# Chain scheduler wait handling, mixer weight-stream order, and ordering between attention heads

A Trainium2 kernel in Tile, reviewed for correctness before it was run.

## The reference

~~~python
import math
import jax, jax.numpy as jnp
from jax import lax
import numpy as np
D_MODEL = 1024
BATCH = 1
SEQ = 256
DEPTH = 2
CHUNK = 64
Q_BLOCK = 128
D_RNN = 1024
N_RNN_BLOCKS = 8
RNN_BLOCK = D_RNN // N_RNN_BLOCKS
CONV_WIDTH = 4
LRU_C = 8.0
N_HEADS = 16
HEAD_DIM = 64
D_ATTN = N_HEADS * HEAD_DIM
D_FF = 2816
EPS = 1e-6
N_BRANCH = 2
OFF_LRU_X = 0
OFF_LRU_G = OFF_LRU_X + D_RNN
OFF_Q = OFF_LRU_G + D_RNN
OFF_K = OFF_Q + D_ATTN
OFF_V = OFF_K + D_ATTN
OFF_F = OFF_V + D_ATTN
OFF_GATE = OFF_F + N_HEADS
D_IN = OFF_GATE + N_BRANCH * D_MODEL
kernel_name = "hybrid_rglru_fox_macaron_encoder"
def rms_norm(x, g):
    xf = x.astype(jnp.float32)
    y = xf * lax.rsqrt(jnp.mean(xf * xf, axis=-1, keepdims=True) + EPS)
    return (y * g.astype(jnp.float32)).astype(x.dtype)
def swiglu_ffn(h, w_up, w_down):
    gate, up = jnp.split(h @ w_up, 2, axis=-1)
    return (jax.nn.silu(gate) * up) @ w_down
def causal_depthwise_conv(x, w, b):
    y = lax.conv_general_dilated(
        x, w[:, None, :].astype(x.dtype), window_strides=(1,),
        padding=[(CONV_WIDTH - 1, 0)],
        dimension_numbers=("NWC", "WIO", "NWC"),
        feature_group_count=x.shape[-1])
    return y + b
def rg_lru(x, w_a, b_a, w_x, b_x, lam):
    bsz, seq, _ = x.shape
    xb = x.reshape(bsz, seq, N_RNN_BLOCKS, RNN_BLOCK)
    r = jax.nn.sigmoid((jnp.einsum("bsnc,ncd->bsnd", xb, w_a).reshape(bsz, seq, D_RNN) + b_a).astype(jnp.float32))
    i = jax.nn.sigmoid((jnp.einsum("bsnc,ncd->bsnd", xb, w_x).reshape(bsz, seq, D_RNN) + b_x).astype(jnp.float32))
    log_a = -LRU_C * r * jax.nn.softplus(-lam.astype(jnp.float32))
    a = jnp.exp(log_a)
    u = jnp.sqrt(-jnp.expm1(2.0 * log_a)) * (i * x.astype(jnp.float32))
    def combine(left, right):
        a_l, b_l = left
        a_r, b_r = right
        return a_l * a_r, a_r * b_l + b_r
    _, h = lax.associative_scan(combine, (a, u), axis=1)
    return h.astype(x.dtype)
def forgetting_attention(q, k, v, f_logit, g_q, g_k):
    bsz, seq = q.shape[0], q.shape[1]
    qn = rms_norm(q, g_q).transpose(0, 2, 1, 3)
    kn = rms_norm(k, g_k).transpose(0, 2, 1, 3)
    vh = v.transpose(0, 2, 1, 3)
    cum = jnp.cumsum(jax.nn.log_sigmoid(f_logit.astype(jnp.float32)), axis=1).transpose(0, 2, 1)
    scale = HEAD_DIM ** -0.5
    outs = []
    for blk in range(seq // Q_BLOCK):
        q0 = blk * Q_BLOCK
        q1 = q0 + Q_BLOCK
        s = jnp.einsum("bhqd,bhkd->bhqk", qn[:, :, q0:q1], kn[:, :, :q1]).astype(jnp.float32) * scale
        s = s + cum[:, :, q0:q1, None] - cum[:, :, None, :q1]
        mask = jnp.arange(q0, q1)[:, None] >= jnp.arange(q1)[None, :]
        s = jnp.where(mask, s, -jnp.inf)
        p = jax.nn.softmax(s, axis=-1)
        outs.append(jnp.einsum("bhqk,bhkd->bhqd", p.astype(vh.dtype), vh[:, :, :q1]))
    o = jnp.concatenate(outs, axis=2)
    return o.transpose(0, 2, 1, 3).reshape(bsz, seq, D_ATTN)
def setup_inputs(seed: int = 0) -> dict:
    key = jax.random.key(seed)
    ks = jax.random.split(key, 24)
    L, D, F = DEPTH, D_MODEL, D_FF
    nrm = lambda k, shape, fan_in: jax.random.normal(k, shape, jnp.float32) * (fan_in ** -0.5)
    gain = lambda k, shape: 1.0 + 0.02 * jax.random.normal(k, shape, jnp.float32)
    small = lambda k, shape: 0.01 * jax.random.normal(k, shape, jnp.float32)
    u = jax.random.uniform(ks[13], (L, D_RNN), jnp.float32, 0.9, 0.999)
    a0 = u ** (1.0 / LRU_C)
    lam = jnp.log(a0) - jnp.log1p(-a0)
    return {
        "x": jax.random.normal(ks[0], (BATCH, SEQ, D), jnp.float32),
        "g_ffn1": gain(ks[1], (L, D)),
        "w_up1": nrm(ks[2], (L, D, 2 * F), D),
        "w_down1": nrm(ks[3], (L, F, D), F),
        "g_mix": gain(ks[4], (L, D)),
        "w_in": nrm(ks[5], (L, D, D_IN), D),
        "b_gate": small(ks[6], (L, N_BRANCH * D)),
        "conv_w": nrm(ks[7], (L, CONV_WIDTH, D_RNN), CONV_WIDTH),
        "conv_b": small(ks[8], (L, D_RNN)),
        "w_a": nrm(ks[9], (L, N_RNN_BLOCKS, RNN_BLOCK, RNN_BLOCK), RNN_BLOCK),
        "b_a": small(ks[10], (L, D_RNN)),
        "w_x": nrm(ks[11], (L, N_RNN_BLOCKS, RNN_BLOCK, RNN_BLOCK), RNN_BLOCK),
        "b_x": small(ks[12], (L, D_RNN)),
        "lam": lam,
        "g_q": gain(ks[14], (L, HEAD_DIM)),
        "g_k": gain(ks[15], (L, HEAD_DIM)),
        "b_forget": jax.random.uniform(ks[16], (L, N_HEADS), jnp.float32, 1.0, 6.0),
        "w_lru_out": nrm(ks[17], (L, D_RNN, D), D_RNN),
        "w_attn_out": nrm(ks[18], (L, D_ATTN, D), D_ATTN),
        "w_o": nrm(ks[19], (L, D, D), D),
        "g_ffn2": gain(ks[20], (L, D)),
        "w_up2": nrm(ks[21], (L, D, 2 * F), D),
        "w_down2": nrm(ks[22], (L, F, D), F),
    }
def reference(x, g_ffn1, w_up1, w_down1, g_mix, w_in, b_gate, conv_w, conv_b,
              w_a, b_a, w_x, b_x, lam, g_q, g_k, b_forget, w_lru_out, w_attn_out,
              w_o, g_ffn2, w_up2, w_down2):
    bsz, seq, _ = x.shape
    assert seq % CHUNK == 0 and seq % Q_BLOCK == 0
    for l in range(DEPTH):
        x = x + 0.5 * swiglu_ffn(rms_norm(x, g_ffn1[l]), w_up1[l], w_down1[l])
        h = rms_norm(x, g_mix[l])
        z = h @ w_in[l]
        z_lx = z[..., OFF_LRU_X:OFF_LRU_G]
        z_lg = z[..., OFF_LRU_G:OFF_Q]
        q = z[..., OFF_Q:OFF_K].reshape(bsz, seq, N_HEADS, HEAD_DIM)
        k = z[..., OFF_K:OFF_V].reshape(bsz, seq, N_HEADS, HEAD_DIM)
        v = z[..., OFF_V:OFF_F].reshape(bsz, seq, N_HEADS, HEAD_DIM)
        f_logit = z[..., OFF_F:OFF_GATE] + b_forget[l]
        gates = jax.nn.sigmoid(z[..., OFF_GATE:] + b_gate[l])
        gate_lru, gate_attn = jnp.split(gates, N_BRANCH, axis=-1)
        xr = causal_depthwise_conv(z_lx, conv_w[l], conv_b[l])
        hr = rg_lru(xr, w_a[l], b_a[l], w_x[l], b_x[l], lam[l])
        y_lru = (jax.nn.gelu(z_lg) * hr) @ w_lru_out[l]
        o = forgetting_attention(q, k, v, f_logit, g_q[l], g_k[l])
        y_attn = o @ w_attn_out[l]
        m = gate_lru * y_lru + gate_attn * y_attn
        x = x + m @ w_o[l]
        x = x + 0.5 * swiglu_ffn(rms_norm(x, g_ffn2[l]), w_up2[l], w_down2[l])
    return x
_drawn_inputs = setup_inputs
def setup_inputs(seed=0):
    import zlib
    import numpy as np
    out = dict(_drawn_inputs(seed))
    spreads = {}
    factors = {'g_ffn1': 4.358,
     'g_mix': 5.119,
     'b_gate': 8.0,
     'conv_b': 2.969,
     'b_a': 8.0,
     'b_x': 8.0,
     'g_q': 8.0,
     'g_k': 8.0,
     'g_ffn2': 5.22}
    for name, (base, spread) in spreads.items():
        noise = np.random.default_rng([zlib.crc32(name.encode()), seed]).standard_normal(out[name].shape)
        drawn = base * np.exp(spread * noise) if base else spread * noise
        out[name] = __import__('jax').numpy.asarray(drawn.astype(out[name].dtype))
    for name, factor in factors.items():
        out[name] = (out[name] * factor).astype(out[name].dtype)
    return out
~~~

## The kernel before

This version gave wrong values:

~~~text
output 0 (1, 256, 1024): relative error 1.216e+00 (under 2e-2 is asked for); farthest at (0, 153, 626): -56.900230407714844 for 80.68824768066406
~~~

Parts that the change does not touch are left out, as marked.

~~~python
from contextlib import ExitStack
import concourse.bass as bass
import concourse.tile as tile
from concourse import mybir
from concourse._compat import with_exitstack
from concourse.masks import make_identity
F32 = mybir.dt.float32
F32R = mybir.dt.float32r
AF = mybir.ActivationFunctionType
ALU = mybir.AluOpType
AX = mybir.AxisListType
P = 128
D = 1024
KD = D // P
T = 256
NT = T // P
L = 2
FF = 2816
H = 16
DH = 64
EPS = 1e-6
OFF_LX, OFF_LG, OFF_Q, OFF_K, OFF_V, OFF_F = 0, 1024, 2048, 3072, 4096, 5120
OFF_GA = OFF_F + H
OFF_GB = OFF_GA + D
BIG = 1e30
FMAX = 3.0e38
RING = 7
RAW = 3
NSLOT = 12
NNAT = 4
NTMP = 3
NLIVE = 2
LEAD = 3
SLACK = 1.5
IDLE = 1.0
HSTEP = 2.5
DEBUG = True
class Chain:
    def __init__(self, gen, ready, eng, bg):
        self.gen, self.ready, self.eng, self.bg = gen, ready, eng, bg
        self.over = False
        self.wait = None
class Rec:
    def __init__(self):
        self.user, self.free = None, False
class Sched:
    def __init__(self):
        self.t = {"p": 0.0, "a": 0.0, "d": 0.0, "g": 0.0}
        self.chains = []
        self.cur = None
        self.split = None
    @property
    def now(self):
        return self.t["p"]
    def use(self, eng, cost, dep=0.0):
        self.t[eng] = max(self.t[eng], dep, self.now) + cost
        return self.t[eng]
    def busy(self, eng):
        return self.t[eng] - self.now
    def add(self, gen, ready=0.0, eng="p", bg=False):
        c = Chain(gen, ready, eng, bg)
        self.chains.append(c)
        return c
    def step(self, c, force=False):
        up, self.cur = self.cur, c
        c.wait = None
        try:
            r = next(c.gen)
            if isinstance(r, tuple):
                c.ready, c.eng = r
            else:
                c.wait = r
                if force:
                    self.need(r)
        except StopIteration:
            c.over = True
            self.chains.remove(c)
        self.cur = up
    def may(self, c):
        if c.wait is not None:
            if not c.wait.over:
                return False
            c.ready = self.now
        if c.eng == "p":
            return c.ready <= self.now
        if c.bg and self.busy(c.eng) > SLACK:
            return False
        return c.ready <= max(self.now, self.t[c.eng]) + 0.05
    def hook(self):
        self.split(LEAD, None)
        for bg in (False, True):
            for c in list(self.chains):
                n = 0
                while c.bg == bg and not c.over and n < 6 and self.may(c):
                    self.step(c)
                    n += 1
        self.split(RING + 1, IDLE)
    def need(self, c):
        while not c.over:
            if c.wait is None:
                self.t["p"] = max(self.now, c.ready if c.eng == "p" else 0.0)
            self.step(c, True)
    def claim(self, ring, n):
        if len(ring) >= n:
            old = ring.pop(0)
            while not old.free:
                assert old.user is not None and old.user is not self.cur
                self.step(old.user, True)
        r = Rec()
        r.user = self.cur
        ring.append(r)
        return r
def act_c(n, ap=0):
    return 0.19 + 0.00083 * n + 0.09 * ap
def dve_c(n):
    return 0.10 + 0.00104 * n
@with_exitstack
def hybrid_encoder_kernel(
    ctx: ExitStack,
    tc: tile.TileContext,
    x_in, g_ffn1, w_up1, w_down1, g_mix, w_in, b_gate, conv_w, conv_b,
    w_a, b_a, w_x, b_x, lam, g_q, g_k, b_forget, w_lru_out, w_attn_out,
    w_o, g_ffn2, w_up2, w_down2, out,
):
    nc = tc.nc
    S = Sched()
    const = ctx.enter_context(tc.tile_pool(name="const", bufs=1))
    raw_p = ctx.enter_context(tc.tile_pool(name="raw", bufs=RAW))
    whi_p = ctx.enter_context(tc.tile_pool(name="whi", bufs=RING))
    wlo_p = ctx.enter_context(tc.tile_pool(name="wlo", bufs=RING))
    slot_p = ctx.enter_context(tc.tile_pool(name="slot", bufs=1))
    nat_p = ctx.enter_context(tc.tile_pool(name="nat", bufs=NNAT))
    tmp_p = ctx.enter_context(tc.tile_pool(name="tmp", bufs=NTMP))
    att_p = ctx.enter_context(tc.tile_pool(name="att", bufs=NLIVE))
    sm_p = ctx.enter_context(tc.tile_pool(name="sm", bufs=2))
    ps_x = ctx.enter_context(tc.tile_pool(name="ps_x", bufs=2, space=bass.MemoryType.PSUM))
    ps_y = ctx.enter_context(tc.tile_pool(name="ps_y", bufs=2, space=bass.MemoryType.PSUM))
    ps_z = ctx.enter_context(tc.tile_pool(name="ps_z", bufs=4, space=bass.MemoryType.PSUM))
    cnt = [0]
    def nm(s):
        cnt[0] += 1
        return f"{s}_{cnt[0]}"
    def new(pool, shape, tag, dt=F32):
        return pool.tile(shape, dt, tag=tag, name=nm(tag))
    nat_ring, z_ring, tmp_ring = [], [], []
    def new_nat(n=512):
        r = S.claim(nat_ring, NNAT)
        return new(nat_p, [P, n], "nat"), r
    def new_tmp(shape=None):
        r = S.claim(tmp_ring, NTMP)
        return new(tmp_p, shape or [P, 512], "tmp"), r
    def bank(pool, tag):
        return pool.tile([P, 512], F32, tag=tag, name=nm(tag))
    def zbank():
        r = S.claim(z_ring, 4)
        return bank(ps_z, "z"), r
    free_slots = list(range(NSLOT))
    def slot(shape, dt=F32):
        i = free_slots.pop(0)
        t = slot_p.tile(shape, dt, tag=f"s{i}", name=nm(f"s{i}"))
        return [t, i]
    def free(s):
        free_slots.append(s[1])
        s[0] = None
    def f32(ap):
        return ap.bitcast(F32)
    def bc(ap, n):
        return ap.unsqueeze(2).to_broadcast([ap.shape[0], ap.shape[1], n])
    hcs = []
    def plan(w, r0, c0, nk, ncol):
        hcs.append((w[r0:r0 + nk * P, c0:c0 + ncol].rearrange("(k p) n -> p k n", p=P), nk, ncol))
    def plan_block(w, c0, ncol=512):
        nk = 1024 // ncol
        for i in range(KD // nk):
            plan(w, i * nk * P, c0, nk, ncol)
    def plan_group(w, c0):
        for hf in range(2):
            plan_block(w, c0 + 512 * hf)
    CH = [(c * 512, min(512, FF - c * 512)) for c in range(6)]
    def plan_down(w, c):
        r0, n = CH[c]
        for hf in range(2):
            for i in range(n // 256):
                plan(w, r0 + 256 * i, hf * 512, 2, 512)
    def plan_ffn(wu, wd):
        for c, (f0, n) in enumerate(CH):
            plan_block(wu, f0, n)
            plan_block(wu, FF + f0, n)
            if c == 5:
                for hf in range(2):
                    for i in range(2):
                        plan(wd, CH[4][0] + 256 * i, hf * 512, 2, 512)
                    plan(wd, CH[5][0], hf * 512, 2, 512)
            elif c:
                plan_down(wd, c - 1)
    def plan_mix(l):
        wi = w_in[l]
        plan_group(wi, OFF_LG)
        plan_group(wi, OFF_LX)
        plan_group(wi, OFF_V)
        for hf in range(2):
            plan_block(wi, OFF_Q + 512 * hf)
            plan_block(wi, OFF_K + 512 * hf)
        plan_group(wi, OFF_GA)
        plan_group(wi, OFF_GB)
        plan_group(w_lru_out[l], 0)
        plan_group(w_attn_out[l], 0)
        plan_group(w_o[l], 0)
    for l in range(L):
        plan_ffn(w_up1[l], w_down1[l])
        plan_mix(l)
        plan_ffn(w_up2[l], w_down2[l])
    NHC = len(hcs)
    raws = {}
    his = {}
    ready = {}
    used = [0] * NHC
    nxt = {"dma": 0, "hi": 0, "lo": 0, "pos": 0}
    def emit_dma():
        i = nxt["dma"]
        if i >= NHC:
            return
        nxt["dma"] += 1
        src, nk, ncol = hcs[i]
        t = new(raw_p, [P, nk, ncol], "raw")
        nc.sync.dma_start(out=t, in_=src)
        raws[i] = t
    def copy_any(out_, in_, n, dep, fast=False):
        a = max(S.t["a"], dep, S.now) + act_c(n)
        d = max(S.t["d"], dep, S.now) + dve_c(n if not fast else n // 2)
        if d < a:
            nc.vector.tensor_copy(out_, in_)
            S.t["d"] = d
        else:
            nc.scalar.copy(out_, in_)
            S.t["a"] = a
        return min(a, d)
    def can_hi():
        i = nxt["hi"]
        return i < NHC and i in raws and (i < RING or used[i - RING] == NT)
    def emit_hi():
        i = nxt["hi"]
        nxt["hi"] += 1
        _, nk, ncol = hcs[i]
        hi = new(whi_p, [P, nk, ncol], "whi", F32R)
        nc.scalar.copy(hi, raws[i])
        his[i] = hi, S.use("a", act_c(1024))
    def emit_lo():
        i = nxt["lo"]
        nxt["lo"] += 1
        _, nk, ncol = hcs[i]
        hi, end = his.pop(i)
        lo = new(wlo_p, [P, nk, ncol], "wlo", F32R)
        nc.vector.tensor_tensor(out=lo, in0=raws.pop(i), in1=f32(hi), op=ALU.subtract)
        S.use("d", dve_c(1024), end)
        ready[i] = (hi, lo)
        emit_dma()
    def split(lead, idle):
        if can_hi() and nxt["hi"] - nxt["pos"] <= lead and (idle is None or S.busy("a") < idle):
            emit_hi()
        i = nxt["lo"]
        if i in his and nxt["lo"] - nxt["pos"] <= lead and his[i][1] <= max(S.now, S.t["d"]) + 0.05 and (
                idle is None or S.busy("d") < idle):
            emit_lo()
    S.split = split
    def get_hc(i):
        while nxt["lo"] <= i:
            if nxt["hi"] == nxt["lo"]:
                assert can_hi()
                emit_hi()
            emit_lo()
        nxt["pos"] = max(nxt["pos"], i)
        return ready[i]
    def visit(i, acc, lhs, k0, tok, first, last, fin=None):
        hi, lo = get_hc(i)
        _, nk, ncol = hcs[i]
        ts = slice(tok * P, tok * P + P)
        for kk in range(nk):
            st, sp = first and kk == 0, last and kk == nk - 1
            nc.tensor.matmul(acc, lhsT=lhs(0, k0 + kk)[:, ts], rhs=hi[:, kk, :], start=st, stop=False)
            nc.tensor.matmul(acc, lhsT=lhs(0, k0 + kk)[:, ts], rhs=lo[:, kk, :], start=False, stop=False)
            nc.tensor.matmul(acc, lhsT=lhs(1, k0 + kk)[:, ts], rhs=hi[:, kk, :], start=False, stop=sp)
            S.use("p", 3 * ncol / 2400.0)
            if kk == nk - 1:
                used[i] += 1
                if used[i] == NT:
                    ready.pop(i)
                if fin is not None:
                    fin()
            if kk * ncol % 512 == 0:
                S.hook()
    hpos = [0]
    def take(n):
        i = hpos[0]
        hpos[0] += n
        return i
    def block(lhs, evac, pool, ncol=512, norm=None, mixed=False):
        nk = 1024 // ncol
        n = KD // nk
        i0 = take(n)
        accs = {}
        order = [(tok, i) for tok in range(NT) for i in range(n)]
        if mixed:
            order = [(tok, i) for i in range(n) for tok in range(NT)]
        for tok, i in order:
            if i == 0:
                a, r = pool()
                accs[tok] = a[:, :ncol], r
            acc, r = accs[tok]
            def fin():
                evac(tok, acc)
                r.free = True
            if norm is not None:
                norm.before(tok, i * nk)
            visit(i0 + i, acc, lhs, i * nk, tok, i == 0, i == n - 1, fin if i == n - 1 else None)
    ident = const.tile([P, P], F32, name="ident")
    upper = const.tile([P, P], F32, name="upper")
    ones = const.tile([P, P], F32, name="ones")
    posm = const.tile([P, 2 * P], F32, name="posm")
    selb = const.tile([P, H], F32, name="selb")
    sela = const.tile([P, H], F32, name="sela")
    addb = const.tile([P, 1], F32, name="addb")
    adda = const.tile([P, 1], F32, name="adda")
    mhalf = const.tile([P, 8], F32, name="mhalf")
    lft = const.tile([P, NT, P], F32, name="lft")
    NROW = 90
    rows_s = slot([NROW, L, P])
    rows = rows_s[0]
    cols = const.tile([P, L, NROW], F32, name="cols")
    gqm = const.tile([P, L], F32, name="gqm")
    g1row = const.tile([KD, P], F32, name="g1row")
    g1col = const.tile([P, KD], F32, name="g1col")
    bfb = const.tile([P, L, H], F32, name="bfb")
    xn = const.tile([P, NT, D], F32, name="xn")
    ssq = const.tile([P, NT, 2], F32, name="ssq")
    msum = const.tile([P, NT], F32, name="msum")
    rstd = const.tile([P, NT], F32, name="rstd")
# ... lines 338 to 402 left out
    class Norm:
        def __init__(self, gcol):
            self.gcol, self.xT, self.done = gcol, None, {}
        def start(self, tok, hf, dep):
            if self.xT is None:
                self.xT = new_xT()
            self.done[tok, hf] = S.add(xT_chain(tok, hf, self.gcol, self.xT, dep), dep)
        def lhs(self):
            return pair(self.xT)
        def before(self, tok, k):
            S.need(self.done[tok, k // 4])
        def scaled(self, tok):
            for hf in range(2):
                S.need(self.done[tok, hf])
        def release(self):
            for s_ in self.xT:
                free(s_)
    def x_update(tok, hf, acc, alpha, nxn):
        xs = xn[:, tok, hf * 512:(hf + 1) * 512]
        nc.vector.scalar_tensor_tensor(out=xs, in0=acc, scalar=alpha, in1=xs, op0=ALU.mult, op1=ALU.add)
        dep = S.use("d", dve_c(512))
        if nxn is None:
            nc.sync.dma_start(out=out[0, tok * P:(tok + 1) * P, hf * 512:(hf + 1) * 512], in_=xs)
        else:
# ... lines 427 to 429 left out
    def ffn(nrm, nxn, mixed=0):
# ... lines 431 to 443 left out
        def down(c, tok, hf, i0, last):
            m = CH[c][1] // 256
            if (tok, hf) not in dacc:
                dacc[tok, hf] = bank(ps_x, "x") if tok == 0 else bank(ps_y, "y")
            S.need(hch[c, tok])
            src = lambda e, k, h=hT[c][0]: h[:, e, k, :]
            for i in range(m):
                fin = None
                if last and i == m - 1:
                    fin = lambda: x_update(tok, hf, dacc[tok, hf], 0.5, nxn)
                visit(i0 + i, dacc[tok, hf], src, 2 * i, tok, c == 0 and i == 0, last and i == m - 1, fin)
        for c, (f0, n) in enumerate(CH):
            hT[c] = slot([P, 2, 4, T], F32R)
# ... lines 457 to 487 left out
    def load_fw(l):
        r, rr = new_tmp([P, KD, H])
        nc.sync.dma_start(out=r, in_=w_in[l, :, OFF_F:OFF_F + H].rearrange("(k p) n -> p k n", p=P))
        hi = const.tile([P, KD, H], F32R, tag="fwh", name=nm("fwh"))
        lo = const.tile([P, KD, H], F32R, tag="fwl", name=nm("fwl"))
# ... lines 493 to 520 left out
    def mix(l, nrm):
# ... lines 522 to 590 left out
        cum = att_p.tile([P, T], F32R, tag="cum", name=nm("cum"), bufs=1)
        todo = []
        late = [None]
        def cum_chain(lfs):
# ... lines 595 to 602 left out
            hi = att_p.tile([P, T], F32R, tag="cumh", name=nm("cumh"), bufs=1)
# ... lines 604 to 632 left out
            ll = new(sm_p, [P, KD], "ll")
            yield from logsig(ll, col(R_LAM, KD), KD)
            nc.vector.tensor_scalar(out=cl, in0=ll, scalar1=-8.0, scalar2=None, op0=ALU.mult)
            nc.vector.tensor_scalar(out=ncl, in0=ll, scalar1=8.0, scalar2=None, op0=ALU.mult)
            lfs = new(sm_p, [P, NT * H], "lfs")
            yield from logsig(lfs, lf.rearrange("p t n -> p (t n)"), NT * H)
            late[0] = S.add(cum_chain(lfs), S.t["d"], "d")
            for n in range(KD):
                yield S.now, "a"
                nc.scalar.activation(t_[:, n, :], r[:, n, :], AF.Tanh, scale=cl[:, n:n + 1])
                nc.scalar.activation(r[:, n, :], r[:, n, :], AF.Exp, scale=ncl[:, n:n + 1])
                a = S.use("a", 2 * act_c(T, 1))
                if n % 2:
                    ns = slice(n - 1, n + 1)
                    yield a, "d"
                    nc.vector.tensor_tensor(out=i_[:, ns], in0=i_[:, ns], in1=xr[0][:, ns], op=ALU.mult)
                    nc.vector.tensor_tensor(out=xr[0][:, ns], in0=r[:, ns], in1=r[:, ns], op=ALU.mult)
                    S.use("d", 2 * dve_c(512))
                    yield S.now, "d"
                    nc.vector.scalar_tensor_tensor(out=t_[:, ns], in0=xr[0][:, ns], scalar=1.0, in1=t_[:, ns],
                                                   op0=ALU.add, op1=ALU.mult)
                    S.use("d", dve_c(512))
            yield S.t["d"], "a"
            for hf in range(2):
                ks = slice(hf * 4, hf * 4 + 4)
                nc.scalar.activation(t_[:, ks], t_[:, ks], AF.Sqrt)
                S.use("a", act_c(1024) + 0.65)
            free(xr)
            s_end = S.t["a"]
            while len(todo) < 2 * NT:
                yield S.now + 0.5, "p"
            for c in todo:
                yield c
            for hf in range(2):
                yield S.now, "a"
                ks = slice(hf * 4, hf * 4 + 4)
                nc.scalar.activation(gT[0][:, ks], gT[0][:, ks], AF.Gelu_apprx_tanh)
                S.use("a", act_c(1024) + 0.65)
            tables[0] = True
            for hf in range(2):
                ks = slice(hf * 4, hf * 4 + 4)
                yield s_end, "d"
                nc.vector.tensor_tensor(out=i_[:, ks], in0=i_[:, ks], in1=t_[:, ks], op=ALU.mult)
                yield S.use("d", dve_c(1024)), "d"
                for n in range(hf * 4, hf * 4 + 4):
                    nc.vector.tensor_tensor_scan(t_[:, n, :], r[:, n, :], i_[:, n, :], 0.0, ALU.mult, ALU.add)
                    yield S.use("d", 0.6), "d"
                yield S.t["a"], "d"
                nc.vector.tensor_tensor(out=gT[0][:, ks], in0=gT[0][:, ks], in1=t_[:, ks], op=ALU.mult)
                S.use("d", dve_c(1024))
            free(ri[0])
            free(ri[1])
            free(th)
            ghT[0], ghT[1] = slot([P, KD, T], F32R), slot([P, KD, T], F32R)
            for hf in range(2):
                ks = slice(hf * 4, hf * 4 + 4)
                yield from split_seg(gT[0][:, ks], ghT[0][0][:, ks], ghT[1][0][:, ks], 1024)
            free(gT)
        tables = [False]
        dbg("f")
        f_logits()
        lru = S.add(lru_chain(), S.now, "p", True)
        def gT_chain(tok, hf, nat, dep):
            yield dep, "p"
            ps, rz = zbank()
            quad(nat[0], ps)
            nat[1].free = True
            yield S.now, "a"
            copy_any(gT[0][:, hf * 4:hf * 4 + 4, tok * P:(tok + 1) * P], k4(ps), 512, S.now)
            rz.free = True
        for hf in range(2):
            def ev_lg(tok, acc):
                nat = new_nat()
                dep = scale_any(nat[0], acc, rs(tok), 512)
                nat[1].user = S.add(gT_chain(tok, hf, nat, dep), dep)
                todo.append(nat[1].user)
            block(lhs, ev_lg, xbank)
        dbg("v")
        V = slot([P, NT, D])
        for hf in range(2):
            def ev_v(tok, acc):
                scale_any(V[0][:, tok, hf * 512:(hf + 1) * 512], acc, rs(tok), 512)
            block(lhs, ev_v, xbank)
        qk = {}
        qk_c = {0: [], 1: []}
        def qk_chain(w, hf, tok, nat, sq, dep):
            yield dep, "d"
            rq = sm_p.tile([P, 8], F32, tag="rq", name=nm("rq"), bufs=4)
            nc.vector.tensor_reduce(out=rq, in_=sq[0].rearrange("p (h d) -> p h d", d=DH), axis=AX.X, op=ALU.add)
            sq[1].free = True
            nc.vector.tensor_scalar(out=rq, in0=rq, scalar1=1.0 / DH, scalar2=EPS, op0=ALU.mult, op1=ALU.add)
            d = S.use("d", dve_c(512) + 0.1)
            nc.gpsimd.tensor_tensor(out=rq, in0=rq, in1=mhalf, op=ALU.pow)
            yield d + 1.8, "d"
            n3 = nat[0].rearrange("p (h d) -> p h d", d=DH)
            nc.vector.tensor_tensor(out=n3, in0=n3, in1=bc(rq, DH), op=ALU.mult)
            yield S.use("d", dve_c(512)), "p"
            ps, rz = zbank()
            quad(nat[0], ps)
            nat[1].free = True
            yield S.now, "a"
            v = k4(ps)
            gcol = gqm[:, l:l + 1] if w == 0 else col(R_GK)
            hi = qk[w, hf][0][:, 0, :, tok * P:(tok + 1) * P]
            lo = qk[w, hf][0][:, 1, :, tok * P:(tok + 1) * P]
            nc.scalar.activation(hi, v, AF.Copy, scale=gcol)
            yield S.use("a", act_c(512, 1)), "d"
            nc.vector.scalar_tensor_tensor(out=lo, in0=v, scalar=gcol, in1=f32(hi), op0=ALU.mult, op1=ALU.subtract)
            S.use("d", dve_c(512))
            rz.free = True
        sums = new(sm_p, [P, 2, H], "sums")
        OT = {}
        obank = {}
        ot_c = []
        def ot_chain(hg, qb, ps):
            rd = new(sm_p, [P, 8], "rd")
            nc.vector.reciprocal(rd, sums[:, qb, hg * 8:hg * 8 + 8])
            nat, rn = new_nat()
            nc.vector.tensor_tensor(out=nat.rearrange("p (h d) -> p h d", d=DH),
                                    in0=ps.rearrange("p (h d) -> p h d", d=DH), in1=bc(rd, DH), op=ALU.mult)
            yield S.use("d", dve_c(512) + 0.15), "p"
            pz, rz = zbank()
            quad(nat, pz)
            rn.free = True
            ts = slice(qb * P, (qb + 1) * P)
            yield from split_seg(k4(pz), OT[hg][0][:, 0, :, ts], OT[hg][0][:, 1, :, ts])
            rz.free = True
        def head_chain(h):
            g, j, b = h // 8, h % 8 // 2, slice((h % 2) * DH, (h % 2) * DH + DH)
            yield S.now, "d"
            ah = new(att_p, [P, T], "ah", F32R)
            bh = new(att_p, [P, T], "bh", F32R)
            cf = f32(cum)
            nc.vector.tensor_scalar(out=ah, in0=cf, scalar1=sela[:, h:h + 1], scalar2=adda, op0=ALU.mult, op1=ALU.add)
            nc.vector.tensor_scalar(out=bh, in0=cf, scalar1=selb[:, h:h + 1], scalar2=addb, op0=ALU.mult, op1=ALU.add)
            yield S.use("d", 0.5), "p"
            ps, rz = zbank()
            for qb in range(2):
                nk = (qb + 1) * P
                o = ps[:, qb * P:qb * P + nk]
                qs = slice(qb * P, (qb + 1) * P)
                for i, (a_, b_) in enumerate(((0, 0), (0, 1), (1, 0))):
                    nc.tensor.matmul(o, lhsT=qk[0, g][0][b, a_, j, qs], rhs=qk[1, g][0][b, b_, j, :nk],
                                     start=(i == 0), stop=False)
                nc.tensor.matmul(o, lhsT=ah[:, qs], rhs=bh[:, :nk], start=False, stop=True)
            S.use("p", 0.75)
            pr = new(att_p, [P, 3 * P], "pr")
            mn = new(sm_p, [P, 2], "mn")
            rdy = []
            for qb in range(2):
                yield S.now, "d"
                nk = (qb + 1) * P
                o = slice(qb * P, qb * P + nk)
                nc.vector.tensor_tensor_reduce(out=pr[:, o], in0=ps[:, o], in1=posm[:, 2 * P - nk:], scale=1.0,
                                               scalar=FMAX, op0=ALU.add, op1=ALU.min, accum_out=mn[:, qb:qb + 1])
                rdy.append(S.use("d", dve_c(nk) + 0.1))
            rz.free = True
            for qb in range(2):
                yield rdy[qb], "a"
                nk = (qb + 1) * P
                o = slice(qb * P, qb * P + nk)
                nc.scalar.activation(pr[:, o], pr[:, o], AF.Exp, bias=mn[:, qb:qb + 1], scale=-1.0,
                                     accum_out=sums[:, qb, h:h + 1])
                S.use("a", act_c(nk, 2))
            yield S.t["a"], "p"
            pz, rz = zbank()
            quad(pr, pz, 3)
            yield S.now, "a"
            pt = new(att_p, [P, 3 * P], "pt")
            yield copy_any(pt, pz[:, :3 * P], 3 * P, S.now), "p"
            rz.free = True
            hg = h // 8
            for qb in range(2):
                if (hg, qb) not in obank:
                    obank[hg, qb] = bank(ps_y, "y")
                o = obank[hg, qb][:, (h % 8) * DH:(h % 8 + 1) * DH]
                for kb in range(qb + 1):
                    nc.tensor.matmul(o, lhsT=pt[:, (qb + kb) * P:(qb + kb + 1) * P], rhs=V[0][:, kb, h * DH:(h + 1) * DH],
                                     start=(kb == 0), stop=(kb == qb))
            S.use("p", 0.4)
            if h % 8 == 7:
                for w in range(2):
                    free(qk[w, hg])
                OT[hg] = slot([P, 2, 4, T], F32R)
                for qb in range(2):
                    ot_c.append(S.add(ot_chain(hg, qb, obank[hg, qb]), S.now, "d"))
                    S.step(ot_c[-1])
        def att_chain():
            while not tables[0]:
                if lru.over:
                    break
                yield S.now + 0.5, "p"
            yield late[0]
            live = []
            for h in range(H):
                for c in qk_c[h // 8]:
                    yield c
                if len(live) >= NLIVE:
                    yield live.pop(0)
                c = S.add(head_chain(h), S.now, "d", True)
                live.append(c)
                yield S.now + HSTEP, "p"
            for c in live:
                yield c
        att = None
        for hf in range(2):
            for w in range(2):
                qk[w, hf] = slot([P, 2, 4, T], F32R)
                def ev_qk(tok, acc):
                    nat = new_nat()
                    scale_any(nat[0], acc, rs(tok), 512)
                    sq = new_tmp()
                    nc.scalar.activation(sq[0], acc, AF.Square, scale=rs(tok))
                    dep = S.use("a", act_c(512, 1))
                    c = S.add(qk_chain(w, hf, tok, nat, sq, dep), dep, "d")
                    nat[1].user = sq[1].user = c
                    S.step(c)
                    qk_c[hf].append(c)
                block(lhs, ev_qk, xbank)
            dbg("qk%d" % hf + (" lru over" if lru.over else ""))
            if hf == 0:
                att = S.add(att_chain(), S.now, "p", True)
        gates = []
        for gi in range(2):
            g = slot([P, NT, D])
            gates.append(g)
            for hf in range(2):
                c0 = gi * D + hf * 512
                bg, rb = new_tmp()
                nc.sync.dma_start(out=bg, in_=b_gate[l, c0:c0 + 512].partition_broadcast(P))
                def ev_gate(tok, acc):
                    nc.vector.scalar_tensor_tensor(out=g[0][:, tok, hf * 512:(hf + 1) * 512], in0=acc, scalar=rs(tok),
                                                   in1=bg, op0=ALU.mult, op1=ALU.add)
                    S.use("d", dve_c(512))
                    rb.free = tok == NT - 1
                block(lhs, ev_gate, xbank)
        nrm.release()
        dbg("gB")
        S.need(att)
        for c in ot_c:
            S.need(c)
        dbg("att")
        free(V)
        for gi in range(2):
            for tok in range(NT):
                nc.scalar.activation(gates[gi][0][:, tok, :], gates[gi][0][:, tok, :], AF.Sigmoid)
                S.use("a", act_c(1024))
        gA, gB = gates[0][0], gates[1][0]
        S.need(lru)
        for hf in range(2):
            def ev_lo(tok, acc):
                sl = gA[:, tok, hf * 512:(hf + 1) * 512]
                nc.vector.tensor_tensor(out=sl, in0=acc, in1=sl, op=ALU.mult)
                S.use("d", dve_c(512))
            block(pair(ghT), ev_lo, xbank)
        free(ghT[0])
        free(ghT[1])
        dbg("lo")
        mT = [slot([P, KD, T], F32R), slot([P, KD, T], F32R)]
        m_c = {0: [], 1: []}
        def m_chain(tok, hf, m, dep):
            yield dep, "p"
            ps, rz = zbank()
            quad(m, ps)
            ks, ts = slice(hf * 4, hf * 4 + 4), slice(tok * P, (tok + 1) * P)
            yield from split_seg(k4(ps), mT[0][0][:, ks, ts], mT[1][0][:, ks, ts])
            rz.free = True
        for hf in range(2):
            def ev_ao(tok, acc):
                sl = slice(hf * 512, (hf + 1) * 512)
                m = gB[:, tok, sl]
                nc.vector.tensor_tensor(out=m, in0=acc, in1=m, op=ALU.mult)
                S.use("d", dve_c(512))
                nc.vector.tensor_tensor(out=m, in0=m, in1=gA[:, tok, sl], op=ALU.add)
                dep = S.use("d", dve_c(512))
                m_c[tok].append(S.add(m_chain(tok, hf, m, dep), dep))
            block(lambda e, k: OT[k // 4][0][:, e, k % 4, :], ev_ao, xbank)
        free(OT[0])
        free(OT[1])
        return mT, gates, m_c
    def mix_out(mT, gates, m_c, nxn):
        lhs = pair(mT)
        for hf in range(2):
            i0 = take(4)
            for tok in range(NT):
                acc = bank(ps_x, "x")
                for i in range(4):
                    if hf == 0 and i % 2 == 0:
                        S.need(m_c[tok][i // 2])
                    visit(i0 + i, acc, lhs, 2 * i, tok, i == 0, i == 3,
                          (lambda: x_update(tok, hf, acc, 1.0, nxn)) if i == 3 else None)
        for s_ in mT + gates:
            free(s_)
    def dbg(s_):
        if DEBUG:
            print("DBG", s_, {k: round(v, 1) for k, v in S.t.items()}, "lead", nxt["lo"] - nxt["pos"], len(S.chains))
    def consts():
        nc.vector.memset(mhalf, -0.5)
        nc.gpsimd.memset(ones, 1.0)
        nc.gpsimd.affine_select(out=upper, in_=ones, pattern=[[1, P]], compare_op=ALU.is_ge, fill=0.0,
                                base=0, channel_multiplier=-1)
        nc.gpsimd.memset(posm, 0.0)
        nc.gpsimd.affine_select(out=posm[:, P:], in_=posm[:, P:], pattern=[[-1, P]], compare_op=ALU.is_ge, fill=BIG,
                                base=0, channel_multiplier=1)
        nc.gpsimd.memset(lft, 0.0)
        nc.gpsimd.memset(adda, 1.0)
        nc.gpsimd.memset(adda[64:128], 0.0)
        nc.gpsimd.memset(addb, 0.0)
        nc.gpsimd.memset(addb[64:128], 1.0)
        nc.vector.tensor_tensor(out=selb, in0=ident[:, 0:H], in1=ident[:, 32:32 + H], op=ALU.add)
        nc.vector.scalar_tensor_tensor(out=sela, in0=ident[:, 64:64 + H], scalar=-1.0, in1=ident[:, 96:96 + H],
                                       op0=ALU.mult, op1=ALU.subtract)
    def rows_chain():
        yield 60.0, "p"
        for l in range(L):
            load_rows(l)
        yield S.now + 15.0, "p"
        for l in range(L):
            ps, rz = zbank()
            nc.tensor.transpose(ps[:, :NROW], rows[:, l, :], ident[:NROW, :NROW])
            yield S.use("p", 0.1), "d"
            nc.vector.tensor_copy(cols[:, l, :], ps[:, :NROW])
            nc.vector.tensor_scalar(out=gqm[:, l:l + 1], in0=cols[:, l, R_GQ:R_GQ + 1], scalar1=-(DH ** -0.5),
                                    scalar2=None, op0=ALU.mult)
            S.use("d", 0.3)
            rz.free = True
        free(rows_s)
        yield from load_fw(0)
    def program():
# ... lines 962 to 982 left out
        for l in range(L):
# ... lines 984 to 987 left out
            if l == 0:
                S.need(rows_c)
            nrm, nx = nx, Norm(cols[:, l, R_G2:R_G2 + KD])
            mix_out(*mix(l, nrm), nx)
# ... lines 992 to 997 left out
_INS = ['x', 'g_ffn1', 'w_up1', 'w_down1', 'g_mix', 'w_in', 'b_gate', 'conv_w', 'conv_b', 'w_a', 'b_a', 'w_x',
        'b_x', 'lam', 'g_q', 'g_k', 'b_forget', 'w_lru_out', 'w_attn_out', 'w_o', 'g_ffn2', 'w_up2', 'w_down2']
_OUTS = [((1, 256, 1024), 'float32')]
def kernel(**inputs):
# ... lines 1002 to 1008 left out
    for name in _INS:
        a = _np.ascontiguousarray(inputs[name])
        arrays[f"in_{name}_dram"] = a
        args.append(nc.dram_tensor(f"in_{name}_dram", a.shape, _mybir.dt.from_np(a.dtype), kind="ExternalInput").ap())
    for i, (shape, dtype) in enumerate(_OUTS):
        dt = _mybir.dt.from_np(_np.dtype(dtype))
        args.append(nc.dram_tensor(f"out_{i}_dram", shape, dt, kind="ExternalOutput").ap())
# ... lines 1016 to 1020 left out
~~~

## The change

The change makes the build-time scheduler honour a chain's pending wait whenever that chain is forced forward, instead of resolving waits only at the moment they are yielded. It streams the LRU input weights ahead of the LRU gate weights, in the order in which the mixer consumes them. It also makes each attention head wait for the previous head before its probability-times-V matmuls, so that the shared output banks are filled in head order and the eighth head can safely close its group.

~~~diff
--- before.py
+++ after.py
@@ -61,18 +61,18 @@
         c = Chain(gen, ready, eng, bg)
         self.chains.append(c)
         return c
     def step(self, c, force=False):
+        if force and c.wait is not None:
+            self.need(c.wait)
         up, self.cur = self.cur, c
         c.wait = None
         try:
             r = next(c.gen)
             if isinstance(r, tuple):
                 c.ready, c.eng = r
             else:
                 c.wait = r
-                if force:
-                    self.need(r)
         except StopIteration:
             c.over = True
             self.chains.remove(c)
         self.cur = up
@@ -194,10 +194,10 @@
             elif c:
                 plan_down(wd, c - 1)
     def plan_mix(l):
         wi = w_in[l]
+        plan_group(wi, OFF_LX)
         plan_group(wi, OFF_LG)
-        plan_group(wi, OFF_LX)
         plan_group(wi, OFF_V)
         for hf in range(2):
             plan_block(wi, OFF_Q + 512 * hf)
             plan_block(wi, OFF_K + 512 * hf)
@@ -756,9 +756,9 @@
             rn.free = True
             ts = slice(qb * P, (qb + 1) * P)
             yield from split_seg(k4(pz), OT[hg][0][:, 0, :, ts], OT[hg][0][:, 1, :, ts])
             rz.free = True
-        def head_chain(h):
+        def head_chain(h, prev):
             g, j, b = h // 8, h % 8 // 2, slice((h % 2) * DH, (h % 2) * DH + DH)
             yield S.now, "d"
             ah = new(att_p, [P, T], "ah", F32R)
             bh = new(att_p, [P, T], "bh", F32R)
@@ -800,8 +800,10 @@
             yield S.now, "a"
             pt = new(att_p, [P, 3 * P], "pt")
             yield copy_any(pt, pz[:, :3 * P], 3 * P, S.now), "p"
             rz.free = True
+            if prev is not None:
+                yield prev
             hg = h // 8
             for qb in range(2):
                 if (hg, qb) not in obank:
                     obank[hg, qb] = bank(ps_y, "y")
@@ -822,15 +824,15 @@
                 if lru.over:
                     break
                 yield S.now + 0.5, "p"
             yield late[0]
-            live = []
+            live, c = [], None
             for h in range(H):
-                for c in qk_c[h // 8]:
-                    yield c
+                for q in qk_c[h // 8]:
+                    yield q
                 if len(live) >= NLIVE:
                     yield live.pop(0)
-                c = S.add(head_chain(h), S.now, "d", True)
+                c = S.add(head_chain(h, c), S.now, "d", True)
                 live.append(c)
                 yield S.now + HSTEP, "p"
             for c in live:
                 yield c
~~~

## The check

The check is the build for the chip, then a run in the instruction-level simulator with its race detector on. The run must end, and the outputs must be finite and agree with the reference within bounds. The ways it can end:

A. it passes
B. a data race: two accesses to the same memory (SBUF, PSUM or DRAM) that nothing orders, a PSUM bank conflict among them
C. a semaphore race: a wait that different increments can meet, or an increment or clear that is not ordered with a wait and can change what the wait sees
D. deadlock or hang: instructions wait on each other for ever, whether the build finds the cycle, the simulator stops, or the run times out
E. NaN or inf turns up in an output or on the way
F. wrong values: finite, but they differ from the reference by more than the check allows
G. a read of memory that was never written or still holds another tile's data, or an access out of bounds
H. the build refuses the kernel: no space, an operand or instruction that the hardware rules do not allow, or a check of the builder such as low-precision accumulation
I. the chip stops the program with an error

## The review, before the run

**Weight stream.** `take(n)` hands out chunks by position only, so plan order must equal the order of `block` calls.
- `block` runs at once, and `block(lhs, ev_lg, xbank)` comes after `S.add(lru_chain(), ...)`. No LX block is visible after that point.
- The LX block must therefore be in the omitted lines before it. The LG block passes no `norm=`, which fits its not being first.
- The old plan fed LG weights to the LX projection and LX weights to LG. Both are two groups of four `[P, 2, 512]` chunks, so nothing failed structurally and the error was of order one.
- The new order LX, LG, V, (Q, K) per half, GA, GB, lru_out, attn_out, w_o matches every visible consumer.

**Forced steps.** Previously a chain left waiting by an unforced `hook` and then forced had `c.wait` cleared and ran past its wait. `S.need(att)` could thus skip a live head. Now `self.need(c.wait)` runs first.
- The new danger is re-entry: X executes, claims a ring slot and forces Y, and Y waits on X.
- That needs a chain holding an unfreed record while it waits. A head sets `rz.free = True` before `yield prev`. `att_chain` holds no records. The visible waits in `lru_chain` hold none.
- The `claim` loop stops once `old.free` is set. The scores bank is freed one yield before the head claims `pz`, so no nested z claim appears there.

**Head order.** Head h waits on head h-1, which was created earlier, so there is no cycle. The rename to `q` stops the `qk_c` loop from overwriting `c`, so `prev` really is the preceding head.
- `ah`, `bh`, `pr`, `pt` and `mn` have two buffers. Head h is created only after head h-2 is over (`yield live.pop(0)`), so at most two of each are live.
- `obank` takes both `ps_y` banks. Head 7 steps both `ot_chain`s inside its final step, and their first step emits the read of the bank. Head 8 reaches its first write only after head 7 is over, so the third y tile follows the readers of the first.
- `free(qk[w, hg])` at `h % 8 == 7` now follows all eight heads' score matmuls. `sums` is complete before `reciprocal`.

**PSUM groups.** Heads share a bank on disjoint columns, and each group is emitted without a yield. A start clears written bits over the bank but keeps the data, as the Trainium skill's PSUM page states, so finished heads survive.

**Slots.** After the LRU ends, xT 2, ghT 2, V 1, qk 4 and gates 2 make 11 of 12. OT replaces two qk slots with one. If the LRU is late but `xr` is free, xT 2, ri 2, th 1, gT 1, V 1 and qk 4 make 11, and the first gate makes 12. This is tight, but head ordering does not delay the LRU directly.

**Numerics.** Scores are negated through `gqm`; `posm` adds BIG and the min is the bias, so masked entries become exp of about -1e30, which is 0. The `sela`/`selb` rows give cum_k - cum_q, the right sign for negated scores. `(1 + a²)·tanh(-log a)` equals 1 - a². The streamed weight products and the QK products use the hi/lo three-term split, which matters because g_q and g_k are scaled by 8.

**Least trusted place.** `for q in qk_c[h // 8]` walks a list that may still be growing. If att reaches head 8 before all four second-half chains exist, the loop can end early and head 8 can read a `qk` that is unwritten or not there yet.
- Two QK blocks need about 20.5 µs of PE, stretched by head work to about 33 µs.
- Eight heads take at least 20 µs by `HSTEP`, realistically 30 µs or more with two live, plus about 5 µs for the first-half chains.
- The margin is thin. However, the earlier version finished with finite values at the same pacing, and waiting on `prev` can hardly make heads faster.

The remaining doubt is a second value fault in omitted code (conv, FFN, cumulative sum) that the swapped weights were hiding.

A 0.68, B 0.02, C 0.01, D 0.05, E 0.02, F 0.13, G 0.05, H 0.03, I 0.01

Forecast: A

## The result

The version passed the check.

## Why

**Weight stream.** `take` gives each `block` call the next chunk numbers by position, and nothing ties a chunk to the projection that uses it.
- `plan_group(wi, OFF_LX)` and `plan_group(wi, OFF_LG)` plan chunks of equal shape and number. A swap therefore passes every shape check and only changes values.
- The diff touches no `block` call, so one consumption order faces two plans. The version that passes has LX first.
- The earlier order must then have multiplied LX by the gate weights and LG by the input weights. An error of order one, such as 1.216, fits such a swap.

**Forced steps.** Before the change, a chain that `hook` had left with `c.wait` set lost that wait when it was next forced: `c.wait = None` ran first, then `next(c.gen)`.
- `if force and c.wait is not None: self.need(c.wait)` now finishes the awaited chain first. `S.need(att)` can no longer run past `yield live.pop(0)` while the popped head is still live.
- The new hazard is a chain that waits while it holds a ring record, because the chain it waits on may claim from that ring. A head sets `rz.free = True` before `yield prev`.
- With those two in the other order, head h-1 could claim a z bank, force head h as its old user, and be asked to run itself while already running. Python would stop the build there (not run).

**Head order.** Head 7 frees `qk[w, hg]` and steps both `ot_chain`s, which read `sums` and `obank`.
- `yield prev` sits before the PV matmuls, and each head waits for its predecessor. When head 7 closes the half, heads 0 to 6 have emitted everything they write.
- Without it, with two heads live, head 7 could finish before head 6. The `reciprocal` could then read a missing sum, and head 6's output could arrive after the bank had been read.
- The rename to `q` matters. With the old loop variable `c`, the inner loop would leave a `qk_chain` in `c`, and `prev` would be that chain instead of the previous head.

**Output banks.** The heads of a half use disjoint columns of one bank per `qb`, and each `start` to `stop` group is emitted without a yield. By the Trainium skill's page on PSUM, a start clears the written bits and keeps the data, so finished heads survive.

**Growing list.** `for q in qk_c[h // 8]` ends early if it catches up with a list still being filled. Order comes from the cost model `S.t` while the kernel is built. The pass therefore settles this for the present shapes and constants, but no line shown forces it.

**Slots.** `free_slots.pop(0)` on an empty list would stop the build. By the review's count, a late LRU makes 12 of 12 at the first gate, and the second gate would then need a slot to be freed first. The build went through, so a slot was free each time.

**Not settled.** The three edits were run together only. The swap is enough to explain the earlier error. Whether the lost waits or the head order also did harm in that run is not shown. The convolution, the cumulative sum and much of the FFN are left out above, and only the pass speaks for them.

## On a chip

The Trainium skill's page on ScalarE says the chip evaluates `Exp`, `Sqrt` and the like from cubic tables with an error bound per function; nothing shown says that the simulator uses the same tables, so the margin on a chip is open. How far the float32r hi/lo products round alike on both is also shown nowhere.

## The review in hindsight

The forecast was right. The deciding step was matching the plan to the `block` calls by position: the old plan "fed LG weights to the LX projection and LX weights to LG", with chunks of equal shape, so the error was in values only. The review inferred that the LX block stands in the omitted lines, and the pass bears this out.

Two details were loose. "The scores bank is freed one yield before the head claims `pz`" miscounts. After `rz.free = True` come two `yield rdy[qb], "a"` and one `yield S.t["a"], "p"`, which makes three yields. The conclusion stands, with more room.

For the growing list, the review leaned on the earlier version having finished "at the same pacing". The change edits `step` itself, and forced chains now wait where they used to run on, so the pacing need not be the same. The time estimate was the better argument. The firmer remark is that the order is fixed at build time by `S.t`, so one pass settles it for these constants.

## What to carry to other kernels

Where weights are streamed by position, compare the plan list with the consuming calls one by one: two blocks of equal shape in the wrong order can build and run, and give finite wrong values. In a build-time scheduler of generators, check that a pending wait survives every way of advancing a chain, and that a chain frees its ring records before it waits on another. Where several chains fill one shared bank, the chain that closes it must be ordered after all the others.
